# A change to a kernel

A Trainium2 kernel in raw Bass. Each change is traced through the code before it is run; then its result is given, and at the end why.

## The inputs

From the reference program:

~~~python
D_MODEL = 1024
BATCH = 1
SEQ = 512
DEPTH = 1
GRID_W = 64
CTX_LEN = 256
NA_HEADS = 8
NA_HEAD_DIM = 64
NA_WIN_ROWS = 8
NA_WIN_COLS = 16
GLA_HEADS = 4
GLA_DK = 64
GLA_DV = 128
GLA_GATE_RANK = 16
GLA_GATE_TAU = 16.0
GLA_LOG_ALPHA_MIN = -1.0
GLA_CHUNK = 64
ROPE_THETA = 10000.0
D_FF = ((8 * D_MODEL + 3 * 256 - 1) // (3 * 256)) * 256
N_MOD = 6
NORM_EPS = 1e-6
NEG_INF = -1e30
NA_WIDTH = NA_HEADS * NA_HEAD_DIM
GLA_QK_WIDTH = GLA_HEADS * GLA_DK
GLA_V_WIDTH = GLA_HEADS * GLA_DV
IN_SPLITS = (NA_WIDTH, NA_WIDTH, NA_WIDTH, GLA_QK_WIDTH, GLA_QK_WIDTH, GLA_V_WIDTH, GLA_V_WIDTH,
             2 * GLA_GATE_RANK, D_MODEL, D_MODEL)
IN_OFFSETS = tuple(int(o) for o in np.cumsum(IN_SPLITS)[:-1])
D_IN = sum(IN_SPLITS)
DEPTH_2 = 2
MLA_HEADS = 8
MLA_NOPE = 64
MLA_ROPE = 32
MLA_V = 64
MLA_Q_RANK = 256
MLA_KV_RANK = 128
Q_BLOCK = 128
CONV_CH = 512
CONV_WIDTH = 31
RET_HEADS = 4
RET_DK = 128
RET_DV = 256
RET_CHUNK = 128
N_BRANCH = 3
ROPE_BASE = 10000.0
def setup_inputs(seed=0):
    out = dict(first_inputs(seed))
    for name, value in second_inputs(seed + 1).items():
        if name != "x":
            out[name + "_2"] = value
    return out
def setup_inputs(seed=0):
    import zlib
    import numpy as np
    out = dict(_drawn_inputs(seed))
    spreads = {}
    factors = {'na_q_norm_g': 8.0,
     'na_k_norm_g': 8.0,
     'na_rpb': 5.838,
     'gla_norm_g': 4.972,
     'ln_ffn_post_2': 3.261,
     'mla_q_norm_2': 8.0,
     'mla_kv_norm_2': 8.0,
     'conv_ln_g_2': 11.345,
     'conv_ln_b_2': 11.568,
     'ret_gn_g_2': 13.002}
    for name, (base, spread) in spreads.items():
        noise = np.random.default_rng([zlib.crc32(name.encode()), seed]).standard_normal(out[name].shape)
        drawn = base * np.exp(spread * noise) if base else spread * noise
        out[name] = __import__('jax').numpy.asarray(drawn.astype(out[name].dtype))
    for name, factor in factors.items():
        out[name] = (out[name] * factor).astype(out[name].dtype)
    return out
~~~

## The kernel

This version passes the check below. Parts that the changes do not touch are left out, as marked.

~~~python
from contextlib import ExitStack
import numpy as np
import concourse.bass as bass
from concourse import mybir
F32 = mybir.dt.float32
F32R = mybir.dt.float32r
I32 = mybir.dt.int32
ACT = mybir.ActivationFunctionType
ALU = mybir.AluOpType
AX = mybir.AxisListType.X
T = 512
TC = 256
EPS = 1e-6
# ... lines 14 to 20 stand in the diff
C3 = float(2 * np.pi - C1 - C2)
PI_IN = 3.1415925
NA_K0 = [0, 64, 192, 256]
PARAMS = [
    ("eps", 1), ("one", 1), ("halfpi", 1), ("neg20", 1),
    ("b_mod", 48), ("norm1_g", 8), ("norm2_g", 8), ("na_q_g", 1), ("na_k_g", 1), ("b_alpha", 4),
    ("gla_norm_g", 1), ("inv_m", 1), ("sgn_m", 1), ("inv_r", 1), ("sgn_r", 1), ("decay", 16),
# ... lines 28 to 38 left out
    def activation(self, *a, **k):
        return lambda e: e.activation(*a, **k)
    def tensor_tensor(self, *a, **k):
        return lambda e: e.tensor_tensor(*a, **k)
    def tensor_scalar(self, *a, **k):
        return lambda e: e.tensor_scalar(*a, **k)
    def scalar_tensor_tensor(self, *a, **k):
        return lambda e: e.scalar_tensor_tensor(*a, **k)
# ... lines 47 to 56 left out
    def transpose(self, *a, **k):
        return lambda e: e.transpose(*a, **k)
# ... lines 59 to 63 left out
class Lane:
    def __init__(self, sem):
        self.sem, self.ops, self.count, self.seen = sem, [], 0, {}
    def wait(self, *tokens):
        for t in tokens:
            if isinstance(t, list):
                self.wait(*t)
                continue
            sem, value = t
            if self.seen.get(id(sem), 0) < value:
                self.seen[id(sem)] = value
                self.ops.append(lambda e, s=sem, v=value: e.wait_ge(s, v))
    def do(self, fn, *tokens):
        self.wait(*tokens)
        self.count += 1
        op = fn(NOTE)
        self.ops.append(lambda e: op(e).then_inc(self.sem, 1))
        return (self.sem, self.count)
    def quiet(self, fn, *tokens):
        self.wait(*tokens)
        self.ops.append(fn(NOTE))
    def dma(self, sem, dst, src, *tokens):
        self.wait(*tokens)
        self.ops.append(lambda e: e.dma_start(dst, src).then_inc(sem, 16))
    def now(self):
        return (self.sem, self.count)
# ... lines 90 to 94 left out
        self.f, self.r, self.after = f, r, []
# ... lines 96 to 98 left out
    def take(self):
        return self.free.pop(0)
    def give(self, page, *tokens):
        page.after = list(tokens)
        self.free.append(page)
def weave(main, sides, every):
    sides = [s for s in sides]
    n = 0
    for _ in main:
        n += 1
        if n % every == 0:
            sides = [s for s in sides if next(s, "end") != "end"]
    for _ in range(100000):
        sides = [s for s in sides if next(s, "end") != "end"]
        if not sides:
            return
    raise ValueError("a side waits for what is never queued")
def program(nc, a, out, order, probe):
    with ExitStack() as ctx:
        def sb(name, shape, dt=F32):
            return ctx.enter_context(nc.sbuf_tensor(name, shape, dt))
        def sem(name):
            return ctx.enter_context(nc.semaphore(name))
        both = []
        for i in range(NPAGE):
# ... lines 124 to 130 stand in the diff
        prm = sb("prm", [128, NPC])
        cst = sb("cst", [128, 5, 128])
        with nc.sbuf_tensor("tabG", [128, 1792], F32) as tabG:
            pass
        tabA = sb("tabA", [128, 1792])
        wal = sb("wal", [32, 2, 256])
        csil = sb("csil", [128, 8, 2])
        ccol = sb("ccol", [128, 8, 2])
        modc = sb("modc", [128, 16, 2])
        modr = sb("modr", [128, 32])
        A1 = sb("A1", [128, 8, 2])
# ... lines 142 to 145 left out
        pe, act, dve, pool, sp = (Lane(sem(n)) for n in ("s_pe", "s_act", "s_dve", "s_pool", "s_sp"))
        s_w = [sem(f"s_w{i}") for i in range(NR)]
# ... lines 148 to 150 left out
        pages = Slots([Page(f[:, :], r[:, :]) for f, r in both])
        mb = Slots([Page(b, None) for b in banks[0:4]])
        sbk = Slots([Page(b, None) for b in banks[4:8]])
        for p in mb.free + sbk.free:
            p.f = p.f[:, :]
        ident, ones, bones = cst[:, 0, :], cst[:, 1, :], cst[:, 2, :]
# ... lines 157 to 160 left out
        def col(name, i=0, n=1):
            o = PCOL[name][0] + i
            return prm[:, o:o + n]
# ... lines 164 to 166 left out
        def load(dst, src, *tokens):
            n = dma_n[0]
            dma_n[0] += 1
            s = s_pg[n % len(s_pg)]
            sp.dma(s, dst, src, *tokens)
            return (s, 16 * (n // len(s_pg) + 1))
# ... lines 173 to 175 left out
        def w_dma(b):
# ... lines 177 to 179 left out
            waits = [wtok[b - NR][0], wtok[b - NR][1]] if b >= NR else []
            sp.dma(s_w[b % NR], wraw[:, b % NR, :, :], a["wst"][b], *waits)
        def w_split(b):
            if b >= NB or b != st["split"]:
                return
            st["split"] += 1
            raw, hi, lo = wraw[:, b % NR, :, :], whi[:, b % NH, :, :], wlo[:, b % NH, :, :]
            landed = (s_w[b % NR], 16 * (b // NR + 1))
            waits = [done[b - NH]] if b >= NH else []
            h = act.do(lambda e: e.activation(hi, raw, ACT.Copy), landed, *waits)
            l = pool.do(lambda e: e.tensor_tensor(lo, raw, bc(hi), ALU.subtract), landed, h, *waits)
            wtok[b] = (h, l)
            w_dma(b + NR)
        def w_next(key):
# ... lines 194 to 196 left out
            if s % 8 == 0:
                w_split(b + NH - 1)
                pe.wait(*wtok[b])
            return b, whi[:, b % NH, s % 8, :], wlo[:, b % NH, s % 8, :]
        def mm(o, l, r, start, stop, *tokens, skip=False):
            return pe.do(lambda e: e.matmul(o, l, r, start=start, stop=stop, skip_group_check=skip), *tokens)
# ... lines 203 to 221 left out
        def split_pages(src, *need):
            H, L = pages.take(), pages.take()
            t = split(src.f, H.r, L.r, H.after, L.after, *need)
            pages.give(src, *t)
            return (H, L, t)
# ... lines 227 to 232 left out
        def rsqrt(vps, width, scale, *need):
# ... lines 234 to 238 left out
            d1 = dve.do(lambda e: e.tensor_tensor(tf, rf, rf, ALU.mult), a1, t.after)
            d2 = dve.do(lambda e: e.scalar_tensor_tensor(tf, tf, -0.5, vf, ALU.mult, ALU.mult), d1, d0)
# ... lines 241 to 244 left out
        class Squares:
            def __init__(self, width=T):
                self.w, self.acc, self.tok = width, None, None
            def add(self, ap, need):
                q = pages.take()
                qf = q.f[:, 0:self.w]
                s = act.do(lambda e: e.activation(qf, ap, ACT.Square), q.after, need)
                if self.acc is None:
                    self.acc, self.tok = q, s
                    return
                af = self.acc.f[:, 0:self.w]
                self.tok = dve.do(lambda e: e.tensor_tensor(af, af, qf, ALU.add), s, self.tok)
                pages.give(q, self.tok)
            def product(self, mat, bks):
                p = bks.take()
                m = mm(p.f[:, 0:self.w], mat, self.acc.f[:, 0:self.w], True, True, self.tok, p.after)
                pages.give(self.acc, m)
                return p, m
            def rstd(self, n, mat, bks, early=None):
                p, m = early if early is not None else self.product(mat, bks)
                r, rt, d0 = rsqrt(p.f[:, 0:self.w], self.w, 1.0 / n, m)
                bks.give(p, d0)
                return r, rt
        def rstd_of(tiles, width, n, mat, bks):
            q = Squares(width)
            for ap, need in tiles:
                q.add(ap, need)
            return q.rstd(n, mat, bks)
# ... lines 273 to 293 stand in the diff
            w_dma(b)
        def ctx_tile(k):
            p, t = XC[k // 2]
            return p.f[:, 256 * (k % 2):256 * (k % 2) + 256], t
        act.wait(t_prm)
        t_cs = act.do(lambda e: e.activation(csil[:, :, :], ccol[:, :, :], ACT.Silu), t_cc)
        sqx, sqc = Squares(T), Squares(TC)
        for k in range(8):
            sqx.add(X[k].f, X[k].w)
# ... lines 303 to 350 stand in the diff
            pages.give(t, s, p)
            H.append((Hk, Lk, [s, p]))
            ap, _ = ctx_tile(k)
            t, h = pages.take(), pages.take()
            dc = dve.do(lambda e, k=k, t=t, ap=ap: e.scalar_tensor_tensor(
                t.f[:, 0:256], ap, A1[:, k, 1:2], rc.f[:, 0:256], ALU.mult, ALU.mult), t.after, XC[k // 2][1], rct)
            d2 = dve.do(lambda e, k=k, t=t: e.tensor_scalar(t.f[:, 0:256], t.f[:, 0:256], modc[:, k, 1:2], None,
                                                            ALU.add), dc)
            s = act.do(lambda e, h=h, t=t: e.activation(h.r[:, 0:256], t.f[:, 0:256], ACT.Copy), d2, h.after)
# ... lines 360 to 362 left out
            HC.append((h, [s, p]))
# ... lines 364 to 367 left out
        R = {}
        hcur = [None, None]
        def proj(name, m, xs, ctx=None, step=2, k0=0, bks=mb):
            o = bks.take()
            pe.wait(o.after)
            groups = [(o.f, xs)]
            oc = None
            if ctx is not None:
                oc = bks.take()
                pe.wait(oc.after)
                groups.append((oc.f[:, 0:256], ctx))
            tok = yield from linear(name, m, range(k0, k0 + len(xs)), groups, step)
            return o, oc, tok
        def wide(items, xs, ctx=None, late=None):
            outs = []
            for name, m in items:
                o = mb.take()
                pe.wait(o.after)
                oc = None
                if ctx is not None:
                    oc = mb.take()
                    pe.wait(oc.after)
                outs.append([o, oc, None])
            n = len(xs)
            for k in range(n):
                for i, (name, m) in enumerate(items):
# ... lines 394 to 396 left out
                    for o, src in ((outs[i][0].f, xs), (ctx and outs[i][1].f[:, 0:256], ctx)):
# ... lines 398 to 402 left out
                        tok = mm(o, lo, xh, False, k == n - 1)
# ... lines 404 to 410 left out
        def to_tokens(src, offs, width, bks, *need):
            b = bks.take()
            pe.wait(b.after, *need)
            for j, o in enumerate(offs):
                tok = pe.do(lambda e, j=j, o=o: e.transpose(b.f[:, j * 128:(j + 1) * 128], src[:, o:o + 128], ident))
            p = pages.take()
            w = 128 * len(offs)
            c = copy_act(p.f[:, 0:w], b.f[:, 0:w], tok, p.after)
            bks.give(b, c)
            return p, c, tok
        def main_gla():
            first = yield from wide([("w_lr", 0), ("wk_g", 0)], hx, hcx)
            o, oc, t = first[0]
            z = pages.take()
            zc = pages.take()
            c1 = copy_act(z.f[0:32, :], o.f[0:32, :], t, z.after)
            c2 = copy_act(zc.f[0:32, 0:256], oc.f[0:32, 0:256], t, zc.after)
            mb.give(o, c1)
            mb.give(oc, c2)
            R["z"] = (z, zc, [c1, c2])
            for m in range(2):
                o, oc, t = first[1] if m == 0 else (yield from proj("wk_g", m, hx, hcx))
                R["kg", m] = rope_gla(o, t)
                kc = pages.take()
                c = copy_act(kc.f[:, 0:256], oc.f[:, 0:256], t, kc.after)
                mb.give(oc, c)
# ... lines 437 to 442 stand in the diff
                    c1 = copy_act(v.f, o.f, t, v.after)
# ... lines 444 to 454 stand in the diff
            dve.wait(q.after)
            for a_ in range(4):
                s, d = 32 * (a_ ^ 1), 32 * a_
                d2 = dve.do(lambda e, s=s, d=d: e.tensor_tensor(q.f[d:d + 32, :], o.f[s:s + 32, :],
                                                                gsin[s:s + 32, :], ALU.mult))
            d3 = dve.do(lambda e: e.tensor_tensor(p.f, p.f, q.f, ALU.add), d1, d2)
            mb.give(o, d2)
            pages.give(q, d3)
            return (p, d3)
        def side_gla():
            while "z" not in R:
                yield
            z, zc, tz = R["z"]
            for m in range(2):
# ... lines 469 to 471 left out
                for dr in range(2):
# ... lines 473 to 480 left out
                    d2 = dve.do(lambda e, lac=lac, b2=b2, bcol=bcol: e.tensor_scalar(
# ... lines 482 to 489 left out
                for dr in range(2):
# ... lines 491 to 496 left out
                    d2 = dve.do(lambda e, lac=lac: e.tensor_scalar(lac.f[:, 0:256], lac.f[:, 0:256], -1.0 / 16,
# ... lines 498 to 513 left out
                for dr in range(2):
# ... lines 515 to 541 left out
                    KE = pages.take()
                    ke = dve.do(lambda e, KE=KE, B=B, dec=dec: e.tensor_tensor(
                        KE.f.rearrange("p (c t) -> p c t", t=64), B.f.rearrange("p (c t) -> p c t", t=64),
                        dec.unsqueeze(2).broadcast_to([128, 8, 64]), ALU.mult), ki, te, KE.after)
                    kw = dve.do(lambda e, lac=lac: e.tensor_tensor(lac.f[:, 0:256], kc.f[:, 0:256],
# ... lines 547 to 556 left out
                for dr in range(2):
# ... lines 558 to 579 left out
                    for par in range(2):
                        pe.wait(ub[par].after)
# ... lines 582 to 589 left out
                    dve.wait(t)
# ... lines 591 to 600 left out
                for hp in range(2):
                    rows = slice(64 * hp, 64 * hp + 64)
                    V, VC, tv = R["vg", 2 * m + hp]
                    atts = []
                    for dr in range(2):
                        E1, qd, B, ki, *_ = work[dr]
                        ab = sbk.take()
                        pe.wait(ab.after, qd, ki)
                        for j in range(4):
                            sl = slice(128 * j, 128 * j + 128)
# ... lines 611 to 620 left out
                    pe.wait(ob.after, tv)
                    for dr in range(2):
                        am, d = atts[dr]
                        for j in range(4):
                            sl = slice(128 * j, 128 * j + 128)
                            t = mm(ob.f[:, sl], V.f[:, sl], am.f[:, sl], dr == 0 and j == 0, False, d, skip=True)
                        pages.give(am, t)
                    for dr in range(2):
                        E1 = work[dr][0]
                        S, sview, s_t = states[dr]
                        for c in range(8):
                            t = mm(ob.f[:, 64 * c:64 * c + 64], sview(c)[rows, :], E1.f[rows, 64 * c:64 * c + 64],
                                   False, dr == 1 and c == 7, s_t, skip=True)
                    og = pages.take()
                    c = copy_act(og.f, ob.f, t, og.after)
                    sbk.give(ob, c)
                    pages.give(V, t)
                    pages.give(VC, t)
                    R["og_raw", 2 * m + hp] = (og, c)
                    yield
                for dr in range(2):
                    pages.give(work[dr][0], t)
                    pages.give(work[dr][2], t)
                    pages.give(states[dr][0][0], t)
# ... lines 645 to 684 stand in the diff
            return ap.rearrange("p (c r) -> p r c", r=8)
# ... lines 686 to 710 stand in the diff
            P = pages.take()
            x = act.do(lambda e: e.activation(P.f, b.f, ACT.Exp, bias=nm, accum_out=sm), d, P.after)
            sbk.give(b, x)
            d2 = dve.do(lambda e: e.reciprocal(rc_, sm), x)
            d3 = dve.do(lambda e: e.tensor_scalar(P.f, P.f, rc_, None, ALU.mult), d2)
            return P, d3
        def attention(jobs, scores, values, finish, ready):
            a_, b_ = {}, {}
            n = len(jobs)
            for i in range(n + 2):
                if i < n:
                    while not ready(jobs[i]):
                        yield
                    b = sbk.take()
                    t = scores(jobs[i], b)
                    a_[i] = softmax(b, t, 80 + 4 * (i % 8))
                    yield
                if 1 <= i <= n:
                    P, d = a_.pop(i - 1)
                    PT, tp, r = to_tokens(P.f, [0, 128, 256, 384], 512, sbk, d)
                    pages.give(P, r)
                    b_[i - 1] = (PT, tp)
                    yield
                if i >= 2:
                    PT, tp = b_.pop(i - 2)
                    t = values(jobs[i - 2], PT, tp)
                    pages.give(PT, t)
                    finish(jobs[i - 2], t)
                    yield
        def side_na():
# ... lines 741 to 748 left out
            def scores(job, b):
# ... lines 750 to 757 left out
                rows = slice(64 * hp, 64 * hp + 64)
                k0 = NA_K0[qt]
                ql = q.f[rows, 128 * qt:128 * qt + 128]
                pe.wait(b.after, tq, tk, tkc)
# ... lines 762 to 768 left out
            def values(job, PT, tp):
                h, qt = job
                m, hp = h // 2, h % 2
                if m not in cur:
                    cur[m] = sbk.take()
                    pe.wait(cur[m].after)
                V, VS, VC, tv = R["vn", m]
# ... lines 776 to 780 left out
                for j in range(4):
                    t = mm(cur[m].f[f, 128 * qt:128 * qt + 128], ls[j], PT.f[:, 128 * j:128 * j + 128], j == 0,
                           j == 3, tp, tv)
                return t
            def finish(job, t):
                h, qt = job
                m = h // 2
                if h % 2 == 1 and qt == 3:
                    o = pages.take()
                    b = cur.pop(m)
                    c = act.do(lambda e: e.activation(rc3(o.f), perm2(b.f), ACT.Copy), t, o.after)
                    sbk.give(b, c)
                    R["o_na", m] = split_pages(o, c)
                    for key in (("qn", m), ("kn", m), ("knc", m)):
                        pages.give(R[key][0], pe.now())
# ... lines 796 to 802 stand in the diff
            bks.give(o, c)
            return g, c
        def main_og():
            for h in range(4):
                o, _, t = yield from proj("w_og", h, hx)
# ... lines 808 to 811 left out
                R["og", h] = (g, d)
        def side_mod():
            while ("vg", 0) not in R:
                yield
            nxt = [mod_load(32), mod_load(33)]
            for c in range(8):
                acc = pages.take()
                for k in range(8):
                    p, land = nxt.pop(0)
                    i = 8 * c + k
                    w = csil[:, k, 0:1]
                    if k == 0:
                        d = dve.do(lambda e, p=p, w=w, acc=acc: e.tensor_scalar(acc.f, p.f, w, None, ALU.mult), land,
                                   acc.after, t_cs)
                    else:
                        d = dve.do(lambda e, p=p, w=w, acc=acc: e.scalar_tensor_tensor(acc.f, p.f, w, acc.f, ALU.mult,
                                                                                      ALU.add), land, d)
                    pages.give(p, d)
                    if i + 2 < 64:
                        nxt.append(mod_load(34 + i))
                    yield
                b = sbk.take()
                for j in range(4):
                    t = mm(b.f[:, j:j + 1], acc.f[:, 128 * j:128 * j + 128], ones[:, 0:1], True, True, d, b.after)
                pages.give(acc, t)
                o = modr[:, 4 * c:4 * c + 4]
                d = dve.do(lambda e, b=b, o=o, c=c: e.tensor_tensor(o, b.f[:, 0:4], col("b_mod", 16 + 4 * c, 4),
                                                                   ALU.add), t)
                sbk.give(b, d)
                yield
            d = dve.do(lambda e: e.scalar_tensor_tensor(A2[:, :], modr[:, 16:24], 1.0, col("norm2_g", 0, 8),
                                                        ALU.add, ALU.mult), d)
            d = dve.do(lambda e: e.tensor_scalar(modr[:, 0:8], modr[:, 0:8], 0.5, None, ALU.mult), d)
            R["mod"] = d
# ... lines 846 to 850 left out
        def chain(*gens):
            for g in gens:
                yield from g
        def room(n):
            for _ in range(1000):
                if len(pages.free) >= n:
                    return
                yield
            raise ValueError("no room")
# ... lines 860 to 865 left out
        def branch(merged, gate, gm, w, xs, gates=None, final=None):
            for m in range(8):
                if gates is None:
                    yield from room(3)
                    o, _, t = yield from proj(gate, gm + m, hcur[0])
                    g, tg = hcur[1](o, t)
                else:
                    g, tg = gates[m]
                o, _, t = yield from proj(w, m, xs)
                d = dve.do(lambda e, g=g, o=o: e.scalar_tensor_tensor(g.f, g.f, 1.0, o.f, ALU.add, ALU.mult), tg, t)
# ... lines 876 to 878 left out
                else:
                    acc, tok = merged[m]
                    tok = dve.do(lambda e, g=g, acc=acc: e.tensor_tensor(acc.f, acc.f, g.f, ALU.add), d, tok)
                    pages.give(g, tok)
                    merged[m] = (acc, tok)
                if final is not None:
                    final.append(split_pages(*merged[m]))
        def free_context():
            for h, _ in HC:
# ... lines 888 to 894 stand in the diff
                pass
        def main_merge1():
            merged = {}
            yield from ready("mod")
            for key, w in (("o_gla", "w_branch_gla"), ("o_na", "w_branch_na")):
                pairs = [R.pop((key, m)) for m in range(4)]
                gates = [R.pop(({"o_na": "w_ma", "o_gla": "w_mb"}[key], m)) for m in range(8)]
                yield from branch(merged, None, 0, w, xk(pairs), gates, M if key == "o_na" else None)
                give_pairs(pairs, pe.now())
        M = []
        run(main_merge1())
        sq = Squares()
# ... lines 907 to 917 left out
        def norm_x2():
            r, rt = sq.rstd(1024, ones, sbk)
            res = []
            last = []
            for k in range(9):
                if k < 8:
# ... lines 924 to 927 left out
                    d2 = dve.do(lambda e, k=k, t=t: e.tensor_scalar(t.f, t.f, modr[:, 8 + k:9 + k], None, ALU.add), d)
                    h = act.do(lambda e, Hk=Hk, t=t: e.activation(Hk.r, t.f, ACT.Copy), d2, Hk.after)
                    last.append((t, Hk, Lk, h))
                if k > 0:
                    t_, H_, L_, h_ = last.pop(0)
                    lo = dve.do(lambda e, t_=t_, H_=H_, L_=L_: e.tensor_tensor(L_.r, t_.f, bc(H_.r), ALU.subtract),
# ... lines 934 to 940 left out
        def main_ffn(sfx, Hf, on_out, rs=None):
            xh = xk(Hf)
            for hf in range(2):
                pairs = []
                for j in range(FH * hf, FH * hf + FH):
# ... lines 946 to 951 left out
                    else:
                        bks = sbk if rs is not None and j == 2 else mb
                        og, _, tg = yield from proj("ffn_gate" + sfx, j, xh, bks=bks)
# ... lines 955 to 987 left out
        def input_hi(v, m):
            H_, L_, q = pages.take(), pages.take(), pages.take()
            h = act.do(lambda e: e.activation(H_.r, X[m].f, ACT.Copy, scale=col(v.gain, m)), X[m].w, H_.after)
            s = act.do(lambda e: e.activation(q.f, X[m].f, ACT.Square), q.after)
            v.hi.append((m, H_, L_, h, q, s))
            if m > 0:
                input_lo(v, *v.hi.pop(0))
            if m == 7:
                input_lo(v, *v.hi.pop(0))
        def input_lo(v, m, H_, L_, h, q, s):
            lo = dve.do(lambda e: e.scalar_tensor_tensor(L_.r, X[m].f, col(v.gain, m), bc(H_.r), ALU.mult,
                                                         ALU.subtract), h, L_.after)
            X[m].rd = [h, lo, s]
            v.pairs.append((H_, L_, [h, lo]))
            if m == 0:
# ... lines 1003 to 1009 stand in the diff
        lg = smal[:, 128:144]
        def side_tables():
            R["tabA"] = load(tabA[:, :], a["tabA"], dve.now())
            pi = pages.take()
            tp = load(pi.f.bitcast(I32), a["pos"], pi.after)
# ... lines 1015 to 1018 left out
            for key, inv, sgn in (("m", "inv_m", "sgn_m"), ("r", "inv_r", "sgn_r")):
                an, kk = pages.take(), pages.take()
                d = dve.do(lambda e, an=an, inv=inv: e.tensor_scalar(an.f, pf.f, col(inv), None, ALU.mult), d0,
# ... lines 1022 to 1049 left out
        def layer(l, rs):
            L = str(l)
# ... lines 1052 to 1058 left out
            def rope96(o, dst, t, *need):
                q = pages.take()
                d1 = dve.do(lambda e: e.tensor_tensor(dst.f[64:96, :], o.f[64:96, :], cosM.f[64:96, :], ALU.mult),
                            t, trM, dst.after, *need)
                d2 = dve.do(lambda e: e.tensor_tensor(q.f[64:96, :], o.f[96:128, :], sinM.f[96:128, :], ALU.mult),
# ... lines 1064 to 1068 left out
            def rope128(o, t):
                cos, sin, tr = big["rope"]
                p, q = pages.take(), pages.take()
                d1 = dve.do(lambda e: e.tensor_tensor(p.f, o.f, cos.f, ALU.mult), t, tr, p.after)
                dve.wait(q.after)
# ... lines 1074 to 1103 left out
            def side_mla():
# ... lines 1105 to 1162 left out
                def values(job, PT, tp):
                    h, qt = job
                    j, hp = h // 2, h % 2
                    if j not in cur:
                        cur[j] = sbk.take()
                        pe.wait(cur[j].after)
# ... lines 1169 to 1195 left out
                jobs = [(h, qt) for h in range(8) for qt in range(4)]
# ... lines 1197 to 1205 left out
            def main_conv():
                for m in range(4):
                    bks = sbk if m == 0 else mb
                    o1, _, t1 = yield from proj("w_cg" + L, m, xh, bks=bks)
                    g, tg = tanh_scaled(o1, t1, bks)
# ... lines 1211 to 1216 left out
            def side_conv():
# ... lines 1218 to 1220 left out
                acc = [pages.take() for _ in range(4)]
                tok = [None] * 4
                for j in [15] + [i for i in range(31) if i != 15]:
                    s = j - 15
                    lo, hi = max(0, -s), min(T, T - s)
                    for m in range(4):
                        w = col("w_dw" + L, 31 * m + j)
                        src, A = ca[m][0].f[:, lo + s:hi + s], acc[m].f[:, lo:hi]
                        if j == 15:
                            tok[m] = dve.do(lambda e, A=A, src=src, w=w: e.tensor_scalar(A, src, w, None, ALU.mult),
                                            ca[m][1], acc[m].after)
                        else:
                            tok[m] = dve.do(lambda e, A=A, src=src, w=w: e.scalar_tensor_tensor(
                                A, src, w, A, ALU.mult, ALU.add), tok[m])
                        yield
                for m in range(4):
                    pages.give(ca[m][0], tok[m])
                    tok[m] = dve.do(lambda e, m=m: e.tensor_scalar(acc[m].f, acc[m].f, 0.5, col("b_dw" + L, m),
                                                                   ALU.mult, ALU.add), tok[m])
                R["conv"] = (acc, tok)
                yield
            def centred(ps, toks, n):
                b = sbk.take()
# ... lines 1244 to 1262 stand in the diff
                                                                     ALU.mult, ALU.mult), rt)
                    c = act.do(lambda e, m=m: e.activation(acc[m].f, acc[m].f, ACT.Silu, bias=col("cln_b" + L, m)),
                               d)
                    R["o_conv", m] = split_pages(acc[m], c)
# ... lines 1267 to 1273 stand in the diff
                    vs.append(scaled(o, t))
                for nm in ("rk", "rq"):
                    o, _, t = yield from proj("w_" + nm + L, h, xh)
                    R[nm, h] = rope128(o, t)
                    v, tv = vs.pop(0)
                    V, tv, r = to_tokens(v.f, [0, 128, 256, 384], 512, mb, tv)
                    pages.give(v, r)
                    R["rv", h, 1 - len(vs)] = (V, tv)
                for e_ in range(2):
                    o, _, t = yield from proj("w_rg" + L, 2 * h + e_, xh)
# ... lines 1284 to 1289 left out
            def side_ret():
                for h in range(4):
# ... lines 1292 to 1314 left out
                    os_, ots = [], []
                    for e_ in range(2):
                        V, tv = R.pop(("rv", h, e_))
                        b = sbk.take()
                        pe.wait(b.after, tv)
                        for j, (at, d) in enumerate(ats):
                            t = mm(b.f, V.f[:, 128 * j:128 * j + 128], at.f, j == 0, j == 3, d)
                        pages.give(V, t)
                        o = pages.take()
                        c = copy_act(o.f, b.f, t, o.after)
                        sbk.give(b, c)
                        os_.append(o)
                        ots.append(c)
# ... lines 1328 to 1336 stand in the diff
                        d = dve.do(lambda e, o=o, e_=e_, h=h: e.scalar_tensor_tensor(
                            o.f, o.f, col("gn_g" + L, 2 * h + e_), r.f, ALU.mult, ALU.mult), rt)
                        d2 = dve.do(lambda e, o=o, g=g: e.scalar_tensor_tensor(o.f, o.f, 0.5, g.f, ALU.mult,
                                                                               ALU.mult), d, tg)
                        pages.give(g, d2)
                        R["o_ret", 2 * h + e_] = split_pages(o, d2)
# ... lines 1343 to 1347 left out
            def main_branch(i, key, n, w):
                yield from ready(*[(key, m) for m in range(n)])
# ... lines 1350 to 1372 left out
            def post_norm(F, sf, g, each):
                r, rt = sf.rstd(1024, ones, mb)
# ... lines 1375 to 1465 left out
def weights(inp):
# ... lines 1467 to 1481 left out
    for l in range(2):
        L = str(l)
# ... lines 1484 to 1508 left out
def params(inp):
# ... lines 1510 to 1532 left out
    for l in range(2):
        L = str(l)
# ... lines 1535 to 1578 left out
~~~

## The check

Each version is built for the chip and then run in the instruction-level simulator with its race detector on. The run must end, and the outputs must be finite and agree with the reference within bounds. A version can fail by a data race, a semaphore race, a deadlock, NaN or inf, wrong values, a read of memory that it has not written, or a refusal by the build. The simulator fills memory that was never written with NaN and refuses most reads of bytes that still belong to an earlier tile.

## Change 1, to the kernel above

~~~diff
--- before.py
+++ after.py
@@ -14,7 +14,7 @@
 FT = 22
 FH = 11
 NB = 429
-NPAGE = 72
+NPAGE = 70
 ROUND = 12582912.0
 C1 = 6.28125
 C2 = float(np.floor((2 * np.pi - C1) * 2.0**20) / 2.0**20)
@@ -124,7 +124,7 @@
             with nc.sbuf_tensor(f"pageF{i}", [128, 512], F32) as pf:
                 pass
             both.append((pf, sb(f"pageR{i}", [128, 512], F32R)))
-        NR, NH = 4, 3
+        NR, NH = 3, 4
         wraw = sb("wraw", [128, NR, 8, 128])
         whi = sb("whi", [128, NH, 8, 128], F32R)
         wlo = sb("wlo", [128, NH, 8, 128], F32R)
@@ -273,21 +273,23 @@
         t_prm = load(prm[:, :], a["prm"])
         t_cc = load(ccol[:, :, :], a["ccol"])
         t_cst = load(cst[:, :, :], a["cst"])
+        def mod_load(i):
+            p = pages.take()
+            return p, load(p.f, a["wmod"][i], p.after)
+        modp = {(0, k): mod_load(k) for k in range(8)}
         X = []
         for k in range(8):
             p = pages.take()
             p.w = [load(p.f, a["xT"][:, k, :], p.after)]
             p.rd = []
             X.append(p)
+        modp.update({(2, k): mod_load(16 + k) for k in range(8)})
         XC = []
         for k in range(4):
             p = pages.take()
             XC.append((p, load(p.f, a["cT"][:, k, :], p.after)))
         w_dma(0)
-        def mod_load(i):
-            p = pages.take()
-            return p, load(p.f, a["wmod"][i], p.after)
-        modp = [mod_load(i) for i in range(32)]
+        modp.update({(c, k): mod_load(8 * c + k) for c in (1, 3) for k in range(8)})
         t_wal = load(wal[:, :, :], a["wal"])
         t_tab = load(tabG[:, :], a["tabG"])
         for b in range(1, NR):
@@ -303,48 +305,56 @@
         for k in range(8):
             sqc.add(*ctx_tile(k))
         pe.wait(t_cst)
-        bm = mb.take()
-        rows = {}
-        pe.wait(bm.after, t_cs)
-        for c in range(5):
-            if c < 4:
-                b = sbk.take()
-                pe.wait(b.after)
-                for k in range(8):
-                    p, land = modp[8 * c + k]
-                    t = mm(b.f[0:2, :], csil[:, k, :], p.f, k == 0, k == 7, land)
-                    pages.give(p, t)
-                rw = pages.take()
-                rows[c] = (rw, act.do(lambda e, rw=rw, b=b: e.activation(rw.f[0:2, :], b.f[0:2, :], ACT.Copy), t,
-                                      rw.after))
-                sbk.give(b, rows[c][1])
-            if c == 1:
-                early_x = sqx.product(ones, mb)
-                early_c = sqc.product(ones, mb)
-            if c >= 1:
-                rw, tr = rows[c - 1]
-                for i in range(4):
-                    m = 4 * (c - 1) + i
-                    t = pe.do(lambda e, m=m, i=i, rw=rw: e.transpose(bm.f[:, 2 * m:2 * m + 2],
-                                                                    rw.f[0:2, 128 * i:128 * i + 128],
-                                                                    ident[0:2, 0:2]), tr)
-                pages.give(rw, t)
-        rx, rxt = sqx.rstd(1024, ones, mb, early_x)
-        rc, rct = sqc.rstd(1024, ones, mb, early_c)
-        bcast = col("b_mod", 0, 16).unsqueeze(2).broadcast_to([128, 16, 2])
-        t_mod = dve.do(lambda e: e.tensor_tensor(modc[:, :, :], bm.f[:, 0:32].rearrange("p (m c) -> p m c", c=2),
-                                                 bcast, ALU.add), t, t_prm)
-        mb.give(bm, t_mod)
-        n1 = col("norm1_g", 0, 8).unsqueeze(2).broadcast_to([128, 8, 2])
-        t_A1 = dve.do(lambda e: e.scalar_tensor_tensor(A1[:, :, :], modc[:, 8:16, :], 1.0, n1, ALU.add, ALU.mult),
-                      t_mod)
+        pe.wait(t_cs)
+        def mod_rows(c):
+            b = sbk.take()
+            pe.wait(b.after)
+            for k in range(8):
+                p, land = modp[c, k]
+                t = mm(b.f[0:2, :], csil[:, k, :], p.f, k == 0, k == 7, land)
+                pages.give(p, t)
+            rw = pages.take()
+            tr = act.do(lambda e: e.activation(rw.f[0:2, :], b.f[0:2, :], ACT.Copy), t, rw.after)
+            sbk.give(b, tr)
+            return rw, tr
+        def mod_columns(half, part, rw, tr):
+            b = mb.take()
+            pe.wait(b.after)
+            for i in range(4):
+                t = pe.do(lambda e, i=i: e.transpose(b.f[:, 2 * i:2 * i + 2], rw.f[0:2, 128 * i:128 * i + 128],
+                                                     ident[0:2, 0:2]), tr)
+            pages.give(rw, t)
+            sl = slice(8 * part + 4 * half, 8 * part + 4 * half + 4)
+            bcast = col("b_mod", sl.start, 4).unsqueeze(2).broadcast_to([128, 4, 2])
+            t = dve.do(lambda e: e.tensor_tensor(
+                modc[:, sl, :], b.f[:, 0:8].rearrange("p (m c) -> p m c", c=2), bcast, ALU.add), t, t_prm)
+            mb.give(b, t)
+            if part == 1:
+                n1 = col("norm1_g", 4 * half, 4).unsqueeze(2).broadcast_to([128, 4, 2])
+                t = dve.do(lambda e: e.scalar_tensor_tensor(A1[:, 4 * half:4 * half + 4, :], modc[:, sl, :], 1.0, n1,
+                                                            ALU.add, ALU.mult), t)
+            return t
+        r0 = mod_rows(0)
+        early_x = sqx.product(ones, sbk)
+        r2 = mod_rows(2)
+        mod_columns(0, 0, *r0)
+        early_c = sqc.product(ones, sbk)
+        rx, rxt = sqx.rstd(1024, ones, sbk, early_x)
+        r1 = mod_rows(1)
+        t_A = [mod_columns(0, 1, *r2)]
+        rc, rct = sqc.rstd(1024, ones, sbk, early_c)
+        r3 = mod_rows(3)
+        mod_columns(1, 0, *r1)
+        H, HC = [], []
         w_split(0)
         w_split(1)
-        H, HC = [], []
+        w_split(2)
         for k in range(8):
+            if k == 4:
+                t_A.append(mod_columns(1, 1, *r3))
             t, Hk, Lk = pages.take(), pages.take(), pages.take()
             d = dve.do(lambda e, k=k, t=t: e.scalar_tensor_tensor(t.f, X[k].f, A1[:, k, 0:1], rx.f, ALU.mult,
-                                                                 ALU.mult), t.after, X[k].w, t_A1, rxt)
+                                                                 ALU.mult), t.after, X[k].w, t_A[k // 4], rxt)
             d2 = dve.do(lambda e, k=k, t=t: e.tensor_scalar(t.f, t.f, modc[:, k, 0:1], None, ALU.add), d)
             s = act.do(lambda e, Hk=Hk, t=t: e.activation(Hk.r, t.f, ACT.Copy), d2, Hk.after)
             p = pool.do(lambda e, Hk=Hk, Lk=Lk, t=t: e.tensor_tensor(Lk.r, t.f, bc(Hk.r), ALU.subtract), s, Lk.after)
@@ -437,6 +447,7 @@
                 R["kgc", m] = (kc, c)
                 o, oc, t = yield from proj("wq_g", m, hx)
                 R["qg", m] = rope_gla(o, t)
+                vals = []
                 for h in (2 * m, 2 * m + 1):
                     o, oc, t = yield from proj("wv_g", h, hx, hcx)
                     v, vc = pages.take(), pages.take()
@@ -444,11 +455,17 @@
                     c2 = copy_act(vc.f[:, 0:256], oc.f[:, 0:256], t, vc.after)
                     mb.give(o, c1)
                     mb.give(oc, c2)
-                    V, tv, r1 = to_tokens(v.f, [0, 128, 256, 384], 512, mb, c1)
-                    VC, tvc, r2 = to_tokens(vc.f, [0, 128], 256, mb, c2)
-                    pages.give(v, r1)
-                    pages.give(vc, r2)
-                    R["vg", h] = (V, VC, [tv, tvc])
+                    vals.append((v, vc, c1, c2))
+                    if len(vals) == 2:
+                        gla_values(h - 1, *vals[0])
+                yield
+                gla_values(2 * m + 1, *vals[1])
+        def gla_values(h, v, vc, c1, c2):
+            V, tv, r1 = to_tokens(v.f, [0, 128, 256, 384], 512, mb, c1)
+            VC, tvc, r2 = to_tokens(vc.f, [0, 128], 256, mb, c2)
+            pages.give(v, r1)
+            pages.give(vc, r2)
+            R["vg", h] = (V, VC, [tv, tvc])
         def rope_gla(o, t):
             p, q = pages.take(), pages.take()
             d1 = dve.do(lambda e: e.tensor_tensor(p.f, o.f, gcos, ALU.mult), t, p.after, t_tab)
@@ -645,40 +662,59 @@
                     pages.give(states[dr][0][1], t)
             pages.give(z, pe.now())
             pages.give(zc, pe.now())
-            for h in range(4):
-                while ("og", h) not in R:
-                    yield
-                o, to = R["og_raw", h]
-                r, rt = rstd_of([(o.f, to)], T, 128, ones, sbk)
-                yield
-                d = dve.do(lambda e, o=o, r=r: e.scalar_tensor_tensor(o.f, o.f, col("gla_norm_g"), r.f, ALU.mult,
-                                                                     ALU.mult), rt, to, act.now())
-                g, tg = R["og", h]
-                d2 = dve.do(lambda e, o=o, g=g: e.scalar_tensor_tensor(o.f, o.f, 0.5, g.f, ALU.mult, ALU.mult),
-                            d, tg)
-                pages.give(r, d)
-                pages.give(g, d2)
-                R["o_gla", h] = split_pages(o, d2)
-                yield
-        def perm(ap):
-            return ap.rearrange("p (r c) -> p c r", c=64)
-        def inperm(ap):
-            return ap.rearrange("p (c r) -> p c r", r=8)
-        def na_norm(o, t, g, width, tag, natural):
+            sqs = {}
+            for i in range(6):
+                if i < 4:
+                    sqs[i] = Squares()
+                    sqs[i].add(R["og_raw", i][0].f, R["og_raw", i][1])
+                    yield
+                if 1 <= i < 5:
+                    sqs[i - 1] = sqs[i - 1].rstd(128, ones, sbk)
+                    yield
+                if i >= 2:
+                    h = i - 2
+                    while ("og", h) not in R:
+                        yield
+                    o, to = R["og_raw", h]
+                    r, rt = sqs.pop(h)
+                    d = dve.do(lambda e, o=o, r=r: e.scalar_tensor_tensor(o.f, o.f, col("gla_norm_g"), r.f, ALU.mult,
+                                                                         ALU.mult), rt, to)
+                    g, tg = R["og", h]
+                    d2 = dve.do(lambda e, o=o, g=g: e.scalar_tensor_tensor(o.f, o.f, 0.5, g.f, ALU.mult, ALU.mult),
+                                d, tg)
+                    pages.give(r, d)
+                    pages.give(g, d2)
+                    R["o_gla", h] = split_pages(o, d2)
+                    yield
+        def na_raw(o, t, width, tag):
             raw = pages.take()
             c = copy_act(raw.f[:, 0:width], o.f[:, 0:width], t, raw.after)
             mb.give(o, c)
-            r, rt = rstd_of([(raw.f[:, 0:width], c)], width, 64, bones, mb)
-            q = pages.take()
-            if natural:
-                d = dve.do(lambda e: e.scalar_tensor_tensor(q.f[:, 0:width], raw.f[:, 0:width], g,
-                                                            r.f[:, 0:width], ALU.mult, ALU.mult), rt, q.after)
-            else:
-                d = dve.do(lambda e: e.scalar_tensor_tensor(perm2(q.f), rc3(raw.f), g, rc3(r.f), ALU.mult,
-                                                            ALU.mult), rt, q.after)
-            pages.give(raw, d)
-            pages.give(r, d)
-            R[tag] = (q, d)
+            R["raw", tag] = (raw, c)
+        def side_na_norm():
+            dve.wait(t_gq)
+            for m in range(4):
+                for tag, g, width in ((("kn", m), col("na_k_g"), 512), (("knc", m), col("na_k_g"), 256),
+                                      (("qn", m), gq, 512)):
+                    while ("raw", tag) not in R:
+                        yield
+                    raw, c = R.pop(("raw", tag))
+                    sq = Squares(width)
+                    sq.add(raw.f[:, 0:width], c)
+                    yield
+                    r, rt = sq.rstd(64, bones, sbk)
+                    yield
+                    q = pages.take()
+                    if width == 256:
+                        d = dve.do(lambda e, q=q, raw=raw, g=g, r=r: e.scalar_tensor_tensor(
+                            q.f[:, 0:256], raw.f[:, 0:256], g, r.f[:, 0:256], ALU.mult, ALU.mult), rt, q.after)
+                    else:
+                        d = dve.do(lambda e, q=q, raw=raw, g=g, r=r: e.scalar_tensor_tensor(
+                            perm2(q.f), rc3(raw.f), g, rc3(r.f), ALU.mult, ALU.mult), rt, q.after)
+                    pages.give(raw, d)
+                    pages.give(r, d)
+                    R[tag] = (q, d)
+                    yield
         def rc3(ap):
             return ap.rearrange("p (r c) -> p r c", c=64)
         def perm2(ap):
@@ -686,25 +722,31 @@
         gq = smal[:, 64:65]
         t_gq = dve.do(lambda e: e.tensor_scalar(gq, col("na_q_g"), 0.125, None, ALU.mult), t_prm)
         def main_na():
-            dve.wait(t_gq)
             for m in range(4):
                 o, oc, t = yield from proj("wk_na", m, hx, hcx)
-                na_norm(o, t, col("na_k_g"), 512, ("kn", m), False)
-                na_norm(oc, t, col("na_k_g"), 256, ("knc", m), True)
+                na_raw(o, t, 512, ("kn", m))
+                na_raw(oc, t, 256, ("knc", m))
+                if m:
+                    na_values(m - 1, *vals)
                 o, oc, t = yield from proj("wv_na", m, hx, hcx)
                 v, vc = pages.take(), pages.take()
                 c1 = copy_act(perm2(v.f), rc3(o.f), t, v.after)
                 c2 = copy_act(vc.f[:, 0:256], oc.f[:, 0:256], t, vc.after)
                 mb.give(o, c1)
                 mb.give(oc, c2)
-                V, tv, r0 = to_tokens(v.f, [0, 128, 256, 384], 512, mb, c1)
-                VS, ts, r1 = to_tokens(v.f, [64, 192, 320], 384, mb, c1)
-                VC, tc, r2 = to_tokens(vc.f, [0, 128], 256, mb, c2)
-                pages.give(v, r1)
-                pages.give(vc, r2)
-                R["vn", m] = (V, VS, VC, [tv, ts, tc])
+                vals = (v, vc, c1, c2)
                 o, oc, t = yield from proj("wq_na", m, hx)
-                na_norm(o, t, gq, 512, ("qn", m), False)
+                na_raw(o, t, 512, ("qn", m))
+            yield
+            yield
+            na_values(3, *vals)
+        def na_values(m, v, vc, c1, c2):
+            V, tv, r0 = to_tokens(v.f, [0, 128, 256, 384], 512, mb, c1)
+            VS, ts, r1 = to_tokens(v.f, [64, 192, 320], 384, mb, c1)
+            VC, tc, r2 = to_tokens(vc.f, [0, 128], 256, mb, c2)
+            pages.give(v, r1)
+            pages.give(vc, r2)
+            R["vn", m] = (V, VS, VC, [tv, ts, tc])
         def softmax(b, t, col0):
             nm, sm, rc_ = smal[:, col0:col0 + 1], smal[:, col0 + 1:col0 + 2], smal[:, col0 + 2:col0 + 3]
             d = dve.do(lambda e: e.tensor_reduce(nm, b.f, AX, ALU.max, negate=True), t)
@@ -796,7 +838,7 @@
                     for p in R["vn", m][0:3]:
                         pages.give(p, pe.now())
             jobs = [(h, qt) for h in range(8) for qt in range(4)]
-            yield from attention(jobs, scores, values, finish, lambda job: ("qn", job[0] // 2) in R)
+            yield from attention(jobs, scores, values, finish, lambda job: ("qn", job[0] // 2) in R and ("vn", job[0] // 2) in R)
         def tanh_gate(o, t, bks):
             g = pages.take()
             c = act.do(lambda e: e.activation(g.f, o.f, ACT.Tanh, scale=0.5), t, g.after)
@@ -888,7 +930,7 @@
                 pages.give(h, pe.now())
             yield
         mains1 = chain(main_gla(), main_og(), main_na(), free_context(), main_gates1())
-        weave(mains1, [chain(side_gla(), side_na()), side_mod()], 1)
+        weave(mains1, [chain(side_gla(), side_na()), side_na_norm(), side_mod()], 1)
         give_pairs(H, pe.now())
         def run(gen):
             for _ in gen:
@@ -1003,7 +1045,8 @@
                 v.sq.acc, v.sq.tok = q, s
             else:
                 acc = v.sq.acc
-                v.sq.tok = pool.do(lambda e: e.tensor_tensor(acc.f, acc.f, q.f, ALU.add), s, v.sq.tok)
+                adder = dve if m in (2, 5, 7) else pool
+                v.sq.tok = adder.do(lambda e: e.tensor_tensor(acc.f, acc.f, q.f, ALU.add), s, v.sq.tok)
                 pages.give(q, v.sq.tok)
         def input_rms(v):
             v.r, v.rt = v.sq.rstd(1024, ones, sbk)
@@ -1244,19 +1287,24 @@
                 pe.wait(b.after)
                 for i, (p, t) in enumerate(zip(ps, toks)):
                     mt = mm(b.f, ones, p.f, i == 0, i == len(ps) - 1, t)
+                sq = Squares()
                 ds = []
                 for p in ps:
                     ds.append(dve.do(lambda e, p=p: e.scalar_tensor_tensor(p.f, b.f, -1.0 / n, p.f, ALU.mult,
                                                                            ALU.add), mt))
+                for p, d in zip(ps, ds):
+                    sq.add(p.f, d)
                 sbk.give(b, ds[-1])
-                return ds
+                return sq
             def side_conv_norm():
                 while "conv" not in R:
                     yield
                 acc, tok = R.pop("conv")
-                ds = centred(acc, tok, 512)
-                yield
-                r, rt = rstd_of([(p.f, d) for p, d in zip(acc, ds)], T, 512, ones, sbk)
+                yield
+                sq = centred(acc, tok, 512)
+                yield
+                yield
+                r, rt = sq.rstd(512, ones, sbk)
                 yield
                 for m in range(4):
                     d = dve.do(lambda e, m=m: e.scalar_tensor_tensor(acc[m].f, acc[m].f, col("cln_g" + L, m), r.f,
@@ -1267,7 +1315,7 @@
                     yield
                 pages.give(r, d)
             def main_ret(h):
-                yield from room(14)
+                yield from room(17)
                 vs = []
                 for e_ in range(2):
                     o, _, t = yield from proj("w_rv" + L, 2 * h + e_, xh)
@@ -1328,9 +1376,12 @@
                         yield
                     for at, _ in ats:
                         pages.give(at, t)
-                    ds = centred(os_, ots, 256)
-                    yield
-                    r, rt = rstd_of([(p.f, d) for p, d in zip(os_, ds)], T, 256, ones, sbk)
+                    yield
+                    sq = centred(os_, ots, 256)
+                    yield
+                    yield
+                    r, rt = sq.rstd(256, ones, sbk)
+                    yield
                     yield
                     for e_ in range(2):
                         o, (g, tg) = os_[e_], R.pop(("rg", h, e_))
~~~

### Trace

1. Hunks in order.
 - `NPAGE` 72 to 70: two fewer F/R page pairs.
 - `NR, NH = 3, 4`: one `wraw` slot fewer, one `whi` and one `wlo` slot more, three `s_w` semaphores.
 - Loads reordered: `mod_load` moves up and `modp` becomes a dict keyed `(c, k)`.
 - The modulation loop is replaced by `mod_rows` and `mod_columns`; `early_x` and `early_c` go to `sbk`; a third prefill `w_split(2)`; `t_A[k // 4]` replaces `t_A1`.
 - `main_gla`: value transposes are delayed through `vals`.
 - `side_gla`: the final norm becomes a three-stage pipeline and `act.now()` goes; `perm` and `inperm` go.
 - `na_norm` splits into `na_raw` (main) and `side_na_norm` (side, `sbk`).
 - `main_na`: values are delayed, and `side_na` readiness also asks for `vn`.
 - `weave` gets a third side.
 - `input_lo`: additions alternate between `dve` and `pool`.
 - `centred` returns a `Squares`; yields added; `room(17)`.

2. Space. A page is 512 x 4 = 2048 bytes per partition, because `pageF` is closed before `pageR` opens at the same place. Two fewer give -4096. One `wraw` slot is 8 x 128 x 4 = 4096, so -4096. One slot each of `whi` and `wlo` gives +8192. The net is 0 bytes, so the SBUF total does not grow.

3. Weight ring. Do three raw slots and four split slots still line up? `w_dma(0)`, then `range(1, NR)` gives 1 and 2. `w_split(0)` waits `(s_w[0], 16)`, writes slot 0 and queues `w_dma(3)`, which waits `wtok[0]`, both tokens just stored. `w_split(1)` and `(2)` queue 4 and 5. The first trip of `w_next`, b=0, calls `w_split(3)`: `st["split"]` is 3, 3 >= NH is false, and raw slot 0 holds block 3 at `(s_w[0], 32)`. At b=1, `w_split(4)` waits `done[0]`; the index is always b-1, exactly as under NH=3. A middle trip, b=100: block 103, split slot 3, raw slot 1, `s_w[1]` at 16 x 35, after block 100's two readers released that slot. The last, b=428: 431 >= NB returns. One DMA per `s_w` is in flight at a time, since block b+NR waits for readers that waited on block b. The Trainium skill warns in its DMA page against two DMAs in flight on one semaphore; this ring does not do that.

4. Load order. The initial count is 3+8+8+8+4+16+2 = 49, the same as before (3+8+4+32+2). The `s_pg` length is in left-out lines, so its rotation cannot be checked further. Each consumer takes the token its own `load` returned, and the dict keys cover c 0..3, k 0..7. Pages taken are 44 of 70.

5. Modulation columns. Chunk c covers m = 4c..4c+3. `mod_columns(0, 0, *r0)` writes `modc` 0:4; `(0, 1, *r2)` writes 8:12; `(1, 0, *r1)` 4:8; `(1, 1, *r3)` 12:16. `b_mod` offsets use the same `sl.start`. `A1` gets 0:4 from 8:12 and 4:8 from 12:16. All correct.
 Is the later `modc[:, k, 0:1]` read ordered? VectorE needs a semaphore for its own read-after-write, as the Trainium skill's VectorE page says. For k=0..3, `d` waits `t_A[0]`, a dve count later than that of `mod_columns(0, 0)`; for k=4..7, `t_A[1]` is later than that of `mod_columns(1, 0)`. The `dc` read of `A1[:, k, 1:2]` follows on the same lane after those waits. Closed by `t_A[k // 4], rxt`.

6. Banks in this block. `mod_rows` takes and returns one `sbk` bank; `early_x` and `early_c` hold at most two, plus one for `mod_rows(2)` or `mod_rows(1)`: within four. `rstd` returns each to the `sbk` it came from. `mod_columns` takes one `mb` bank and releases it on the dve token that read it. All four `mb` are free for `wide`, which needs 2 x 2 = 4. PE has already waited `t_cst` and `t_cs`; dve waits `t_prm`.

7. GLA values. For m=0: h=0 stores one entry; h=1 makes length 2, so `gla_values(0, *vals[0])`; after a yield, `gla_values(1, *vals[1])`. For m=1 the heads are 2 and 3. `v` and `vc` stay owned until `r1` and `r2`. The gate by which `side_gla` awaits `R["vg", ...]` is in left-out lines, so the delay cannot be closed from the print.

8. Removal of `act.now()`. Can dve overwrite `o.f` while ACT still squares it? `add` makes `tok = s`; `product` has PE wait `self.tok`; `rstd` passes that matmul's `m` to `rsqrt`, whose result is `rt`; `d` waits `rt`. The chain Square, matmul, rsqrt, overwrite is complete. The pipeline runs i=0..5: squares at 0..3, rstd at 1..4, finish at 2..5, so head 3 is squared at 3, reduced at 4 and finished at 5. Each `sqs` entry is an object, then a tuple, then popped.

9. NA norm. `main_na` stores `("raw", ("kn", m))`, then knc, then qn; the side consumes in that order. Widths are 512, 256, 512, and only knc takes the straight layout. `raw` is read by ACT, then by dve `d`; `pages.give(raw, d)` suffices, because `rt` follows the Square through PE. `gq` is covered by `dve.wait(t_gq)`, issued before any use. `bones` is in `cst`, already waited by PE. `side_na_norm` holds no `sbk` bank across a yield, because `rstd` takes and returns it in one call; `side_mod` does likewise. Attention holds one accumulating bank in `cur`; the banks of `side_gla` across yields are partly left out.

10. NA values. At m=0 `if m` skips; at m=1, `na_values(0, *vals)` uses the tuple before reassignment; after the loop `na_values(3, *vals)`. Could `values` look up a missing `vn`? The new `ready` asks for it. The `qn` entry is the last of its three normalised tiles, so kn and knc exist then too. No mutual waiting follows: neither `main_na` nor `side_na_norm` asks for attention results.

11. `input_lo`. With the adder on dve for m=2, 5, 7, each add waits `s` and `v.sq.tok`, the previous add's token whichever engine made it. m=2 waits the pool token of m=1; m=3 waits dve's; m=7 ends on dve, and `product` waits that token. Both operands are SBUF pages starting at partition 0. Each lane carries its own count, so the tokens stay consistent.

12. `centred`. `ds` are dve writes; each Square waits its own `d`; sums chain through `self.tok`; the in-place scaling waits `rt`. Bank `b` is released on `ds[-1]`, the last dve reader. Both callers use the new return value, with 512 and 256. Added yields only delay queueing, and every wait still names an operation queued earlier, so no cycle of waits arises.

13. Page supply. The new staging holds some extra pages (raw tiles, up to three norm pages, squares across yields) with two fewer in the pool. An empty `free` list would stop the build. Many users are left out, so the sum cannot be formed; `room(17)` raises the reserve where the retention side now holds more.

14. Weighing. Every printed dependency closes. The riskiest access is dve's in-place write of `o.f` without `act.now()`, closed by `self.tok` in `product` and `rt` in `d`. What remains is page exhaustion or an unseen gate, both possible but unsupported by the printed lines. The change is expected to pass.

Verdict before the run: it passes the check (chance of passing: 75 in 100).

### Result

The version passed the check.

## Why change 1 passed

A near version failed with a data race:

~~~text
PsumBankConflict: PSUM bank conflict (core 0): PE WRITE(bank0) and the earlier DVE READ(bank0) both use PSUM bank 0, partitions 0-31, and nothing orders them: the earlier instruction is DVE instruction #15 and engine PE is only synchronized with DVE instructions through #14.
Prior Instruction I-18716 : DVE TensorTensor wait:S[s_pg0]>=16 out=[dt.float32@modc_set:[[32, 128], [1, 8]]] in=[dt.float32@bank0_set:[[512, 128], [1, 8]], dt.float32@prm_set+4:[[453, 128], [1, 4], [0, 2]]] op=AluOpType.add  update:S[s_dve]++1
[cut]
~~~

From that version to this one:

~~~diff
--- before.py
+++ after.py
@@ -306,6 +306,5 @@
             sqc.add(*ctx_tile(k))
         pe.wait(t_cst)
-        bms = [mb.take(), mb.take()]
-        pe.wait(bms[0].after, bms[1].after, t_cs)
+        pe.wait(t_cs)
         def mod_rows(c):
             b = sbk.take()
@@ -320,16 +319,16 @@
             return rw, tr
         def mod_columns(half, part, rw, tr):
+            b = mb.take()
+            pe.wait(b.after)
             for i in range(4):
-                o = 8 * part + 2 * i
-                t = pe.do(lambda e, i=i, o=o: e.transpose(bms[half].f[:, o:o + 2], rw.f[0:2, 128 * i:128 * i + 128],
-                                                          ident[0:2, 0:2]), tr)
+                t = pe.do(lambda e, i=i: e.transpose(b.f[:, 2 * i:2 * i + 2], rw.f[0:2, 128 * i:128 * i + 128],
+                                                     ident[0:2, 0:2]), tr)
             pages.give(rw, t)
             sl = slice(8 * part + 4 * half, 8 * part + 4 * half + 4)
             bcast = col("b_mod", sl.start, 4).unsqueeze(2).broadcast_to([128, 4, 2])
             t = dve.do(lambda e: e.tensor_tensor(
-                modc[:, sl, :], bms[half].f[:, 8 * part:8 * part + 8].rearrange("p (m c) -> p m c", c=2), bcast,
-                ALU.add), t, t_prm)
+                modc[:, sl, :], b.f[:, 0:8].rearrange("p (m c) -> p m c", c=2), bcast, ALU.add), t, t_prm)
+            mb.give(b, t)
             if part == 1:
-                mb.give(bms[half], t)
                 n1 = col("norm1_g", 4 * half, 4).unsqueeze(2).broadcast_to([128, 4, 2])
                 t = dve.do(lambda e: e.scalar_tensor_tensor(A1[:, 4 * half:4 * half + 4, :], modc[:, sl, :], 1.0, n1,
~~~

The place most easily broken is the PSUM bank in `mod_columns`. Each call now runs `b = mb.take()` and `pe.wait(b.after)`, transposes into `b`, lets VectorE read it in the `ALU.add` into `modc[:, sl, :]`, and hands it back with `mb.give(b, t)`, where `t` is that read's token. The next taker of the bank therefore waits for the read.

The near version took `bms` once and kept one bank per `half` for both parts. Part 1's transposes wrote other columns (`o = 8 * part + 2 * i`) of the bank that VectorE could still be reading for part 0. They waited only on `tr`, a ScalarE token. The message fits: the prior instruction is the VectorE `TensorTensor` reading `bank0_set` columns 0 to 7 into `modc` from offset 0, DVE #15, while PE was synchronized only through #14. The writer's instruction is cut, but part 1 of half 0 makes the only later PE writes to that bank before `mb.give` hands it on with a token to wait for.

The deciding rule is on the PSUM skill page: TensorE and VectorE may not touch one bank and 32-partition quadrant at once, even at disjoint columns. The message applies it to partitions 0-31.

The trace in hindsight. The forecast was right. Step 6 decided it: one `mb` bank per call, released "on the dve token that read it", though `pe.wait(b.after)` was not quoted and step 14 ranked the removed `act.now()` as riskier. Recounted: 49 initial loads, 44 pages, a net of 0 bytes, and block 103 in split slot 3, raw slot 1, at 16 x 35, all hold. Steps 3, 4, 7, 9 and 13 rested partly on left-out lines: `done`, the `s_pg` rotation, the `vg` gate, bank holders and page supply. The pass settles those doubts for the simulated run, not for the chip.

To carry over. When transposes by TensorE and reads by VectorE alternate on a PSUM bank, check that each new write waits for the last read of that bank and quadrant, even where the columns differ.
